# A change to a kernel

A Trainium2 kernel in raw Bass. Each change is traced through the code before it is run; then its result is given, and at the end why.

## The inputs

From the reference program:

~~~python
D_MODEL = 1024
BATCH = 1
SEQ = 256
DEPTH = 2
N_MIXERS = 2
EPS = 1e-6
ML_H = 4
ML_DV = 2 * D_MODEL // ML_H
ML_DQK = ML_DV // 2
ML_QK = ML_H * ML_DQK
ML_V = ML_H * ML_DV
ML_PROJ = 2 * ML_QK + 2 * ML_V + 2 * ML_H
ML_CHUNK = 64
CONV_K = 4
DA_DH = 64
DA_DV = 2 * DA_DH
DA_H = D_MODEL // DA_DV
DA_QK = DA_H * 2 * DA_DH
DA_PROJ = 2 * DA_QK + DA_H * DA_DV
DA_EPS = 1e-5
Q_BLOCK = 128
N_GROUPS = 4
EXPERTS_PER_GROUP = 8
N_EXPERTS = N_GROUPS * EXPERTS_PER_GROUP
TOP_K_IN_GROUP = 2
D_EXPERT = D_MODEL // 4
TOK_BLOCK = 128
kernel_name = 'hybrid_mlstm_diffattn_hmoe'
_drawn_inputs = setup_inputs
def setup_inputs(seed: int = 0) -> dict:
    key = jax.random.key(seed)
    ks = jax.random.split(key, 32)
    n_a = (DEPTH + 1) // 2
    n_b = DEPTH // 2
    D = D_MODEL
    def nrm(k, shape, scale):
        return jax.random.normal(k, shape, jnp.float32) * scale
    return {
        'x': nrm(ks[0], (BATCH, SEQ, D), 1.0),
        'norm_mix': 1.0 + nrm(ks[1], (DEPTH, D), 0.01),
        'norm_ffn': 1.0 + nrm(ks[2], (DEPTH, D), 0.01),
        'ml_w_in': nrm(ks[3], (n_a, D, ML_PROJ), D ** -0.5),
        'ml_conv': nrm(ks[4], (n_a, CONV_K, 2 * ML_QK), 0.5),
        'ml_b_i': nrm(ks[5], (n_a, ML_H), 0.1),
        'ml_b_f': jnp.linspace(3.0, 6.0, ML_H)[None, :] + nrm(ks[6], (n_a, ML_H), 0.01),
        'ml_norm': 1.0 + nrm(ks[7], (n_a, ML_V), 0.01),
        'ml_w_out': nrm(ks[8], (n_a, ML_V, D), ML_V ** -0.5),
        'da_w_in': nrm(ks[9], (n_b, D, DA_PROJ), D ** -0.5),
        'da_lq1': nrm(ks[10], (n_b, DA_DH), 0.1),
        'da_lk1': nrm(ks[11], (n_b, DA_DH), 0.1),
        'da_lq2': nrm(ks[12], (n_b, DA_DH), 0.1),
        'da_lk2': nrm(ks[13], (n_b, DA_DH), 0.1),
        'da_norm': 1.0 + nrm(ks[14], (n_b, DA_DV), 0.01),
        'da_w_out': nrm(ks[15], (n_b, DA_H * DA_DV, D), (DA_H * DA_DV) ** -0.5),
        'moe_w_group': nrm(ks[16], (DEPTH, D, N_GROUPS), D ** -0.5),
        'moe_b_group': nrm(ks[17], (DEPTH, N_GROUPS), 0.01),
        'moe_w_expert': nrm(ks[18], (DEPTH, D, N_EXPERTS), D ** -0.5),
        'moe_b_expert': nrm(ks[19], (DEPTH, N_EXPERTS), 0.01),
        'moe_w_gu': nrm(ks[20], (DEPTH, N_EXPERTS, D, 2 * D_EXPERT), D ** -0.5),
        'moe_w_down': nrm(ks[21], (DEPTH, N_EXPERTS, D_EXPERT, D), D_EXPERT ** -0.5),
        'final_norm': 1.0 + nrm(ks[22], (D,), 0.01),
    }
def setup_inputs(seed=0):
    import zlib
    import numpy as np
    out = dict(_drawn_inputs(seed))
    spreads = {}
    factors = {'ml_b_i': 64.0,
     'ml_norm': 12.755,
     'da_lq1': 6.59,
     'da_norm': 31.059,
     'moe_b_group': 26.403,
     'moe_b_expert': 10.792,
     'final_norm': 30.831,
     'norm_ffn': 6.371}
    for name, (base, spread) in spreads.items():
        noise = np.random.default_rng([zlib.crc32(name.encode()), seed]).standard_normal(out[name].shape)
        drawn = base * np.exp(spread * noise) if base else spread * noise
        out[name] = __import__('jax').numpy.asarray(drawn.astype(out[name].dtype))
    for name, factor in factors.items():
        out[name] = (out[name] * factor).astype(out[name].dtype)
    return out
~~~

## The kernel

This version passes the check below. Parts that the changes do not touch are left out, as marked.

~~~python
import math
from collections import deque
from contextlib import ExitStack
import concourse.bass as bass
from concourse import mybir
F32 = mybir.dt.float32
F32R = mybir.dt.float32r
BF16 = mybir.dt.bfloat16
I32 = mybir.dt.int32
U32 = mybir.dt.uint32
ALU = mybir.AluOpType
ACT = mybir.ActivationFunctionType
AX_X = mybir.AxisListType.X
P = 128
D = 1024
T = 256
NT = T // P
DC = D // P
EPS = 1e-6
HM = 4
DQK = 256
DV = 512
QC = 2 * HM * DQK // P
VM = HM * DV
VC = VM // P
TAPS = 4
HA = 8
DH = 64
DVA = 128
DA_EPS = 1e-5
G = 4
EG = 8
E = G * EG
F = D // 4
LOGITS = G + E
TOP = 8
LG_W = E + TOP
BIG = 1e30
# ... lines 39 to 47 stand in the diff
AFTER = (2, 4, 6, 7)
DA_BLOCKS = (0, 2, 1, 3, 4, 5)
QK_BANK = (0, 2, 4, 4)
SCORES_AT = (3, 8, 12, 16, 18, 21, 24, 26)
TURN_AT = (8, 12, 16, 18, 21, 24, 26, 29)
VALUES_AT = (25, 27, 28, 30)
VALUE_BANK = (7, 7, 7, 7, 7, 0, 1, 2)
AHEAD = 3
NPOS = 2 * T
W_TOP = 128
XS = NPOS + W_TOP
UE = 3
U_ML_IN = 24
U_ML_OUT = 8
U_MOE = UE * 44
U_DA_IN = 12
U_DA_OUT = 4
U0_ML_OUT = U_ML_IN
U0_MOE0 = U0_ML_OUT + U_ML_OUT
U0_DA_IN = U0_MOE0 + U_MOE
U0_DA_OUT = U0_DA_IN + U_DA_IN
U0_MOE1 = U0_DA_OUT + U_DA_OUT
U_ALL = U0_MOE1 + U_MOE
# ... lines 71 to 77 stand in the diff
N_OVER = 12
PART_W = 32
COL_RUNS = ((0, 0, N_RANK), (32, 0, N_WIDE), (64, 0, 1))
N_RANKED = sum(hi - lo for _, lo, hi in COL_RUNS)
C_RANKED = N_KEPT
C_OVER = C_RANKED + N_RANKED
N_COL = C_OVER + N_OVER
N_PICK = N_COL - N_KEPT
def ranked_column(base, rank):
    at = C_RANKED
    for b, lo, hi in COL_RUNS:
        if b == base and lo <= rank < hi:
            return at + rank - lo
        at += hi - lo
    raise ValueError((base, rank))
class Part:
    def __init__(self, slot, col, first):
        self.slot, self.col, self.first = slot, col, first
def slot_order():
    slots = [("kept", e) for e in range(N_KEPT)]
    over = 0
    for k, rank in enumerate(range(N_WIDE, N_RANK)):
        slots.append(("rank", rank))
        if k % 3 and over < N_OVER:
            slots.append(("over", over))
            over += 1
        if k % 5 == 1 and k < 15:
            slots.append(("rank", (1, 0, 2)[k // 5]))
    return slots
SLOTS = slot_order()
SLOT_COL = []
PARTS = []
LAST_PART = []
for _slot, (_kind, _k) in enumerate(SLOTS):
    if _kind == "kept":
        _own = [_k]
    elif _kind == "over":
        _own = [C_OVER + _k]
    else:
        _own = [ranked_column(_b, _k) for _b, _lo, _hi in COL_RUNS if _lo <= _k < _hi]
    SLOT_COL.append(_own[0])
    for _n, _col in enumerate(_own):
        PARTS.append(Part(_slot, _col, _n == 0))
    LAST_PART.append(len(PARTS) - 1)
N_SLOT = len(SLOTS)
UNITS_IN_ORDER = [(0, 0), (0, 1)]
for _slot in range(1, N_SLOT):
    UNITS_IN_ORDER += [(_slot, 0), (_slot, 1), (_slot - 1, 2)]
UNITS_IN_ORDER.append((N_SLOT - 1, 2))
UNIT_OF = {_own: _n for _n, _own in enumerate(UNITS_IN_ORDER)}
N_PART = len(PARTS)
COLS_MADE = 7 + P // PART_W * (2 + len(COL_RUNS)) + len(COL_RUNS)
OVER_PART = min(_n for _n, _part in enumerate(PARTS) if _part.col >= C_OVER)
def place_units():
    free = deque(range(RING))
    last = [None] * (RING + SPARE)
    places, prior = [], []
    for u in range(U_ALL):
        layer = 0 if u < U0_DA_IN else 1
        n = u - (U0_MOE0, U0_MOE1)[layer]
        if u in (U0_DA_IN, U0_DA_OUT):
            free = deque(p for p in free if p < RING)
        if 0 <= n < U_MOE and n in SPARE_AT[layer]:
# ... lines 141 to 147 stand in the diff
    return places, prior
PLACE, PRIOR = place_units()
NTH = [PLACE[:_u].count(_p) + 1 for _u, _p in enumerate(PLACE)]
RANK, CNT, CUM, LEFT, FROM, CAP, OVER, OVER_FROM, UNITS, BEFORE = range(1, 11)
C_CONV = 0
C_MLN = TAPS * QC
C_DAN = C_MLN + VC
N_COLS = C_DAN + 1
def program(nc, x, norm_mix, norm_ffn, ml_w_in, ml_conv, ml_b_i, ml_b_f, ml_norm, ml_w_out,
            da_w_in, da_lq1, da_lk1, da_lq2, da_lk2, da_norm, da_w_out,
            moe_w_group, moe_b_group, moe_w_expert, moe_b_expert, moe_w_gu, moe_w_down,
            final_norm, out):
    with ExitStack() as ctx:
        def sb(name, shape, dt=F32):
            return ctx.enter_context(nc.sbuf_tensor(name, shape, dt))
        def sem(name):
# ... lines 164 to 171 stand in the diff
        qkT = big[:, 0:QC * T].rearrange("p (c t) -> p c t", c=QC)
        v_sb = big[:, 4096:8192].rearrange("p (i v) -> p i v", i=NT)
        og = big[:, 8192:12288].rearrange("p (i v) -> p i v", i=NT)
        vA = big[:, 4096:6144].rearrange("p (i v) -> p i v", i=NT)
        Xs = big[:, 0:DC * XS].rearrange("p (c s) -> p c s", c=DC)
# ... lines 177 to 185 stand in the diff
        sT = wk[:, 1536:2304].rearrange("p (b n) -> p b n", b=2)
# ... lines 187 to 192 stand in the diff
        a_sb = wk[0:64, 768:1024].rearrange("p (b f) -> p b f", b=2)
        gr = wk[0:HM, 0:8 * T].rearrange("h (r t) -> h r t", t=T)
        hitT = sb("hitT", [P, 2, T], F32R)
        rel = sb("rel", [P, N_COL])
        rank_of = sb("rank_of", [E, N_RANKED])
        pick = sb("pick", [E, N_PICK])
        keys = wk[0:E, 1408:1440]
        keys_t = wk[0:E, 1440:1472]
        per_expert = sb("per_expert", [E, 16])
        kept_row = sb("kept_row", [E, E])
        kept_col = sb("kept_col", [E, 1])
        over_from = sb("over_from", [E, 8])
        over_no = sb("over_no", [E, N_OVER])
        col_cnt = sb("col_cnt", [P, N_COL])
        col_pos = sb("col_pos", [P, N_COL])
        first_at = sb("first_at", [1, N_COL], I32)
        expert_of = sb("expert_of", [1, N_COL], I32)
# ... lines 210 to 215 stand in the diff
        neg_ts = sb("neg_ts", [P, P])
        ident_b = sb("ident_b", [P, P], BF16)
        neg_qk = sb("neg_qk", [P, P], BF16)
        att_r = sb("att_r", [P, HA, 4])
        ones = sb("ones", [P, 1])
        ones_b = sb("ones_b", [P, P], BF16)
        earlier_b = sb("earlier_b", [P, P], BF16)
        earlier = sb("earlier", [E, E])
        expert_col = sb("expert_col", [E, 1])
        warm_in = sb("warm_in", [P, 1])
        warm_out = sb("warm_out", [P, 1])
        par_rows = sb("par_rows", [N_COLS, P])
        par = sb("par", [P, N_COLS])
        g_mix = sb("g_mix", [P, 2, DC])
        g_ffn = sb("g_ffn", [P, 2, DC])
        w_gate = sb("w_gate", [P, DC, 2 * HM])
        wg_h = wh[:, 2:4, :].rearrange("p b (k m) -> p (b k) m", m=P)
        wg_l = wl[:, 2:4, :].rearrange("p b (k m) -> p (b k) m", m=P)
        xnh = xTh[:, :, :].rearrange("p c t -> p (c t)").rearrange("p (i d) -> p i d", i=NT)
        xnl = xTl[:, :, :].rearrange("p c t -> p (c t)").rearrange("p (i d) -> p i d", i=NT)
        g_fin = big[:, SPARE_COL[0]:SPARE_COL[0] + D]
        hit = wh[:, 2:4, :]
        hit_1 = wl[:, 2:4, :]
        yh = wh[:, 0, :]
        yl = wl[:, 0, :]
        gT = wk[0:2 * HM, 2048:2048 + T]
        b_i = sb("b_i", [HM, 1])
        b_f = sb("b_f", [HM, 1])
        w_rout = sb("w_rout", [P, 2, DC, LOGITS])
        b_rout = sb("b_rout", [P, 2, NT, LOGITS])
        lam_s = sb("lam_s", [P, 8])
        st = sb("st", [P, 64])
        gc = sb("gc", [P, NT, 2 * HM])
        lg = sb("lg", [P, NT, LG_W])
        expert_no = sb("expert_no", [P, E])
        group_no = sb("group_no", [P, E])
        top = sb("top", [P, 2, NT, TOP])
        top_at = sb("top_at", [P, 2, NT, TOP], U32)
        rt = wk[:, 1024:1024 + 6 * NT * E].rearrange("p (n i e) -> p n i e", n=6, i=NT)
        asg = wk[:, 1472:1472 + NT * E // 2].bitcast(BF16).rearrange("p (i e) -> p i e", i=NT)
        zeros = sb("zeros", [P, E])
        rank_w = sb("rank_w", [P, E])
        ps = ctx.enter_context(nc.psum_tensor("ps", [P, 8, 512], F32))
        unit_loaded = [sem(f"unit_loaded{i}") for i in range(RING + SPARE)]
# ... lines 260 to 263 left out
        gu_mm = sem("gu_mm")
        sg_ready = sem("sg_ready")
        upper_copied = sem("upper_copied")
        pre_added = sem("pre_added")
        a_ready = sem("a_ready")
        a_T = sem("a_T")
        aT_ready = sem("aT_ready")
        y_mm = sem("y_mm")
        yh_made = sem("yh_made")
        yl_made = sem("yl_made")
        hitT_made = sem("hitT_made")
        put_mm = sem("put_mm")
        cnt_mm = sem("cnt_mm")
        pick_ready = sem("pick_ready")
        cols_mm = sem("cols_mm")
        experts_known = sem("experts_known")
        firsts_known = sem("firsts_known")
        units_known = sem("units_known")
        before_mm = sem("before_mm")
        over_picked = sem("over_picked")
        over_mm = sem("over_mm")
        over_known = sem("over_known")
        gates_known = sem("gates_known")
        pos_known = sem("pos_known")
        pos_mm = sem("pos_mm")
        wrow_mm = sem("wrow_mm")
        wrow_copied = sem("wrow_copied")
        small_split = sem("small_split")
        wg_zero = sem("wg_zero")
        xh_ready = sem("xh_ready")
        xl_ready = sem("xl_ready")
        gates_sel = sem("gates_sel")
        gates_copied = sem("gates_copied")
        pads_zero = sem("pads_zero")
        cols_made = sem("cols_made")
        asg_ready = sem("asg_ready")
# ... lines 300 to 305 stand in the diff
        g_mix_loaded = sem("g_mix_loaded")
        w_gate_loaded = sem("w_gate_loaded")
        conv_tap = sem("conv_tap")
        act_warm = sem("act_warm")
        warm_ready = sem("warm_ready")
        out_made = sem("out_made")
        res_T = sem("res_T")
        xrT_dve = sem("xrT_dve")
        xrT_act = sem("xrT_act")
        rms_ready = sem("rms_ready")
        xnh_ready = sem("xnh_ready")
        xnl_ready = sem("xnl_ready")
        par_loaded = sem("par_loaded")
        consts_loaded = sem("consts_loaded")
        tables_made = sem("tables_made")
        pool_step = sem("pool_step")
        par_T = sem("par_T")
        par_ready = sem("par_ready")
        act_step = sem("act_step")
        dve_step = sem("dve_step")
        squares = sem("squares")
        ms_ready = sem("ms_ready")
        root_ready = sem("root_ready")
        xn_ready = sem("xn_ready")
        xn_T = sem("xn_T")
        gates_mm = sem("gates_mm")
        gates_read = sem("gates_read")
        gate_exp = sem("gate_exp")
        gate_pre = sem("gate_pre")
        gate_rows = sem("gate_rows")
        gate_emt = sem("gate_emt")
        gate_cols_mm = sem("gate_cols_mm")
        gate_cols = sem("gate_cols")
        rows_bcast = sem("rows_bcast")
        conv_done = sem("conv_done")
        qk_ready = sem("qk_ready")
# ... lines 342 to 344 left out
        wt_ready = sem("wt_ready")
        s_ready = sem("s_ready")
        pv_mm = sem("pv_mm")
        hsq = sem("hsq")
        hms = sem("hms")
        hroot = sem("hroot")
        y_ready = sem("y_ready")
        y_T = sem("y_T")
        yh_ready = sem("yh_ready")
        yl_ready = sem("yl_ready")
        diag_ready = sem("diag_ready")
        res_done = sem("res_done")
        log_mm = sem("log_mm")
        gneg = sem("gneg")
        gsum = sem("gsum")
        ediff = sem("ediff")
        eexp = sem("eexp")
        lam_p = sem("lam_p")
        lam_e = sem("lam_e")
        asc_mm = sem("asc_mm")
        asc_max = sem("asc_max")
        aex = sem("aex")
        aw_ready = sem("aw_ready")
        aw_T = sem("aw_T")
        awT_ready = sem("awT_ready")
        apv = sem("apv")
        apv_read = sem("apv_read")
        att_sq = sem("att_sq")
        g_fin_loaded = sem("g_fin_loaded")
        out_ready = sem("out_ready")
        out_stored = sem("out_stored")
        wm_in = ml_w_in[0].rearrange("(p c) n -> p c n", c=DC)
        wd_in = da_w_in[0].rearrange("(p c) n -> p c n", c=DC)
        wm_out = ml_w_out[0].rearrange("(c p) n -> p c n", p=P)
        wd_out = da_w_out[0].rearrange("(c p) n -> p c n", p=P)
        def unit(u):
# ... lines 381 to 386 stand in the diff
        def unit_is_there(eng, u):
            eng.wait_ge(loaded(u), 16 * NTH[u])
# ... lines 389 to 395 stand in the diff
            else:
                sp.wait_ge(pv_mm, HM)
        def slot_free(sp, u):
            old = PRIOR[u]
            layer = 0 if u < U0_DA_IN else 1
            n = u - (U0_MOE0, U0_MOE1)[layer]
            if n in SPARE_AT[layer]:
                spare_free(sp, layer, SPARE_AT[layer].index(n))
            if old is None:
                return
            for stage, u0, n in MIX:
                if u0 <= old < u0 + n:
                    sp.wait_ge(l_made, 4 * (SPLIT0[stage] + old - u0 + 1))
                    return
            layer = 0 if old < U0_DA_IN else 1
            slot, k = UNITS_IN_ORDER[old - (U0_MOE0, U0_MOE1)[layer]]
            sp.wait_ge(gu_mm if k < 2 else y_mm, layer * N_PART + LAST_PART[slot] + 1)
        @block.sync
        def _(sp):
            def load(u, src, shape):
                slot_free(sp, u)
                dst = unit(u).rearrange("p (c n) -> p c n", c=shape)
                sp.dma_start(dst, src).then_inc(loaded(u), 16)
            def load_in(u0, w, blocks, u_block=0):
                for n, nb in enumerate(blocks):
                    for k in range(2):
                        load(u0 + 2 * (u_block + n) + k, w[:, 4 * k:4 * k + 4, nb * CH:(nb + 1) * CH], 4)
            def load_out(u0, w, units):
                for k in range(units):
                    load(u0 + k, w[:, 2 * k:2 * k + 2, :], 2)
            def moe(layer):
                gu = moe_w_gu[layer].rearrange("e (p c) f -> e p c f", c=DC)
                dn = moe_w_down[layer].rearrange("e (c p) n -> e p c n", c=2)
                u0 = (U0_MOE0, U0_MOE1)[layer]
                chosen = {}
                for n, (slot, j) in enumerate(UNITS_IN_ORDER):
# ... lines 432 to 437 left out
                    if j == 0:
                        if kind == "rank":
                            sp.wait_ge(experts_known, layer + 1)
                        else:
                            sp.wait_ge(over_known, layer + 1)
                        at = SLOT_COL[slot]
                        chosen[slot] = (sp.value_load(expert_of[0:1, at:at + 1], min_val=0, max_val=E - 1),
                                        sp.value_load(used[0:1, at:at + 1], min_val=0, max_val=1))
                    e, any_left = chosen[slot]
                    slot_free(sp, u)
                    src = gu[bass.ds(e, 1), :, 4 * j:4 * j + 4, :] if j < 2 else dn[bass.ds(e, 1), :, :, :]
                    sp.dma_start(unit(u).rearrange("p (c n) -> p c n", c=src.shape[2]),
                                 src.rearrange("e p c f -> p (e c) f"), cond=any_left).then_inc(loaded(u), 16)
            for i in range(NT):
                sp.dma_start(xres[:, i, :], x[0, i * P:(i + 1) * P, :]).then_inc(x_loaded, 16)
            sp.dma_start(g_mix[:], norm_mix.rearrange("l (p c) -> p l c", c=DC)).then_inc(g_mix_loaded, 16)
            sp.dma_start(w_gate[:], wm_in[:, :, U_ML_IN // 2 * 512:]).then_inc(w_gate_loaded, 16)
            load_in(0, wm_in, range(RING // 2))
            sp.dma_start(b_i[:], ml_b_i.rearrange("o h -> h o")).then_inc(consts_loaded, 16)
            sp.dma_start(b_f[:], ml_b_f.rearrange("o h -> h o")).then_inc(consts_loaded, 16)
            sp.dma_start(g_ffn[:], norm_ffn.rearrange("l (p c) -> p l c", c=DC)).then_inc(consts_loaded, 16)
            for layer in range(2):
                sp.dma_start(w_rout[:, layer, :, E:], moe_w_group[layer].rearrange("(p c) g -> p c g", c=DC)).then_inc(consts_loaded, 16)
                sp.dma_start(w_rout[:, layer, :, 0:E], moe_w_expert[layer].rearrange("(p c) g -> p c g", c=DC)).then_inc(consts_loaded, 16)
                for i in range(NT):
                    sp.dma_start(b_rout[:, layer, i, E:], moe_b_group[layer:layer + 1, :].to_broadcast([P, G])).then_inc(consts_loaded, 16)
                    sp.dma_start(b_rout[:, layer, i, 0:E], moe_b_expert[layer:layer + 1, :].to_broadcast([P, E])).then_inc(consts_loaded, 16)
            for n, src in enumerate((da_lq1, da_lk1, da_lq2, da_lk2)):
                sp.dma_start(lam_in[:, n, :], src.to_broadcast([P, DH])).then_inc(consts_loaded, 16)
            load_in(0, wm_in, range(RING // 2, U_ML_IN // 2), RING // 2)
# ... lines 468 to 472 left out
            last = max(u for u in range(U_ALL) if PLACE[u] == RING)
            slot, k = UNITS_IN_ORDER[last - U0_MOE1]
            sp.wait_ge(gu_mm if k < 2 else y_mm, N_PART + LAST_PART[slot] + 1)
            sp.dma_start(g_fin, final_norm.rearrange("(o d) -> o d", o=1).to_broadcast([P, D])).then_inc(g_fin_loaded, 16)
            for i in range(NT):
                sp.wait_ge(out_ready, i + 1)
                sp.dma_start(out[0, i * P:(i + 1) * P, :], xn[:, i, :]).then_inc(out_stored, 16)
            sp.wait_ge(out_stored, 16 * NT)
        @block.gpsimd
        def _(pool):
# ... lines 483 to 487 left out
            def done(ins):
                steps[0] += 1
                ins.then_inc(pool_step, 1)
                pool.wait_ge(pool_step, steps[0])
# ... lines 492 to 524 left out
            table(nc.gpsimd.memset(kept_row[:, 0:N_KEPT], float(KEPT_W)))
            table(nc.gpsimd.memset(kept_col[:], 0.0))
            table(nc.gpsimd.memset(kept_col[0:N_KEPT, :], float(KEPT_W)))
            table(nc.gpsimd.iota(over_from[:], [[32, 8]], base=0, channel_multiplier=0, allow_small_or_imprecise_dtypes=True))
            table(nc.gpsimd.iota(over_no[:], [[1, N_OVER]], base=0, channel_multiplier=0, allow_small_or_imprecise_dtypes=True))
            for p0 in range(0, P, PART_W):
                table(nc.gpsimd.iota(rel[p0:p0 + PART_W, 0:N_KEPT], [[0, N_KEPT]], base=1, channel_multiplier=1,
# ... lines 532 to 543 left out
            for layer in range(2):
# ... lines 545 to 549 left out
                nc.gpsimd.memset(Xs[:, :, NPOS:XS], 0.0).then_inc(pads_zero, 1)
                nc.gpsimd.memset(w_row[:, :, NPOS:XS], 0.0).then_inc(pads_zero, 1)
        @block.scalar
        def _(act):
# ... lines 554 to 571 left out
            def evac_T(n, g_col):
                for c in range(DC):
                    act.wait_ge(xn_T, 2 * n + c // 2 + 1)
                    nc.scalar.mul(xTh[:, c, :], ps[:, 4 + c // 2, c % 2 * T:(c % 2 + 1) * T], g_col[:, c:c + 1]).then_inc(xh_ready, 1)
# ... lines 576 to 583 left out
            def output(u0, ch0, chunks, T0, n, g_cols):
                def pair(b):
                    act.wait_ge(y_T, T0 // 2 + b + 1)
                    for c in (2 * b, 2 * b + 1):
                        nc.scalar.mul(xTh[:, c % DC, :], ps[:, 4 + b % 4, c % 2 * T:(c % 2 + 1) * T], g_cols(c)).then_inc(yh_ready, 1)
# ... lines 589 to 610 left out
            def ml_after(nb, k):
                c = 4 * nb + k
                if nb < 4:
# ... lines 614 to 617 left out
                    nc.scalar.mul(conv_u[:, c % 2, :], ps[:, c % 8, 0:T], w).then_inc(conv_tap, 1)
                if 0 < c <= QC:
                    act.wait_ge(conv_done, c)
                    nc.scalar.activation(qkT[:, c - 1, :], conv_u[:, (c - 1) % 2, :], ACT.Silu).then_inc(qk_ready, 1)
# ... lines 622 to 667 left out
            def experts(layer, first_two):
                n0 = layer * N_PART
                def window(n, at=None):
# ... lines 671 to 673 left out
                    if n == N_KEPT:
# ... lines 675 to 677 left out
                    if at is None:
                        at = act.value_load(first_at[0:1, part.col:part.col + 1], min_val=0, max_val=XS - PART_W)
                    nc.scalar.copy(xw[:, n % 2, :, :], Xs[:, :, bass.ds(at, PART_W)]).then_inc(xw_ready, 1)
# ... lines 681 to 702 left out
            def moe(layer):
                n = 2 * layer + 1
                warm(ACT.Sqrt)
                for i in range(NT):
# ... lines 707 to 713 left out
                    nc.scalar.mul(xnh[:, i, :], xres[:, i, :], st[:, 6 + i:7 + i]).then_inc(xnh_ready, 1)
# ... lines 715 to 723 left out
                first_two = [act.value_load(first_at[0:1, part.col:part.col + 1], min_val=0, max_val=XS - PART_W) for part in PARTS[0:2]]
                for c in range(0, DC, 2):
                    act.wait_ge(gath_mm, DC * layer + c + 1)
# ... lines 727 to 732 left out
            def da_after(nb, k):
                act.wait_ge(chunk_used, 4 * SPLIT0["da_in"] + 8 * (nb + 1))
                nc.scalar.copy(qkT[:, 4 * DA_BLOCKS[nb] + k, :], ps[:, QK_BANK[nb] + k // 2, k % 2 * T:(k % 2 + 1) * T]).then_inc(qk_ready, 1)
# ... lines 736 to 750 left out
            def head_squares(h):
# ... lines 752 to 754 left out
                for i in range(NT):
                    sq = nc.scalar.activation(conv_u[:, i, 0:DVA], og[:, i, h * DVA:(h + 1) * DVA], ACT.Square,
# ... lines 757 to 802 left out
        def _(dve):
            steps = [0]
            def done(ins):
                steps[0] += 1
                ins.then_inc(dve_step, 1)
                dve.wait_ge(dve_step, steps[0])
            def norm(n):
                for i in range(NT):
                    dve.wait_ge(squares, NT * n + i + 1)
                    nc.vector.tensor_scalar(st[:, 2 + i:3 + i], st[:, i:i + 1], 1.0 / D, EPS, ALU.mult, ALU.add).then_inc(ms_ready, 1)
# ... lines 813 to 820 left out
            def evac_T(n, g_col):
                for c in range(DC):
                    if c % 2 == 0:
                        dve.wait_ge(xh_ready, DC * (n // 2) + c + 2)
                    nc.vector.scalar_tensor_tensor(out=xTl[:, c, :], in0=ps[:, 4 + c // 2, c % 2 * T:(c % 2 + 1) * T],
# ... lines 826 to 834 left out
            def output(u0, ch0, chunks, T0, n, g_cols):
                def pair(b):
                    dve.wait_ge(yh_ready, T0 + 2 * b + 2)
                    for c in (2 * b, 2 * b + 1):
                        nc.vector.scalar_tensor_tensor(out=xTl[:, c % DC, :], in0=ps[:, 4 + b % 4, c % 2 * T:(c % 2 + 1) * T],
# ... lines 840 to 859 left out
            def low_rows(layer, i):
                dve.wait_ge(xnh_ready, NT * layer + i + 1)
                nc.vector.scalar_tensor_tensor(out=xnl[:, i, :], in0=xres[:, i, :], scalar=st[:, 6 + i:7 + i], in1=xnh[:, i, :].bitcast(F32),
                                               op0=ALU.mult, op1=ALU.subtract).then_inc(xnl_ready, 1)
            def router_input(layer, chunks_done):
# ... lines 865 to 868 left out
                def mean_square(i):
                    dve.wait_ge(squares, NT * n + i + 1)
                    nc.vector.tensor_scalar(st[:, 2 + i:3 + i], st[:, i:i + 1], 1.0 / D, EPS, ALU.mult, ALU.add).then_inc(ms_ready, 1)
# ... lines 872 to 906 left out
            nc.vector.tensor_copy(gT, ps[0:2 * HM, 7, 0:T]).then_inc(gates_copied, 1)
            def ml_after(nb, k):
# ... lines 909 to 911 left out
                u = conv_u[:, c % 2, :]
                src = ps[:, c % 8, 0:T]
                dve.wait_ge(conv_tap, c + 1)
                for tap in range(TAPS - 2, -1, -1):
                    lag = TAPS - 1 - tap
                    w = par[:, C_CONV + tap * QC + c:C_CONV + tap * QC + c + 1]
                    ins = nc.vector.scalar_tensor_tensor(out=u[:, lag:T], in0=src[:, 0:T - lag], scalar=w,
                                                         in1=u[:, lag:T], op0=ALU.mult, op1=ALU.add)
# ... lines 920 to 923 left out
            for nb in range(12):
# ... lines 925 to 940 left out
                if nb == 6:
                    dve.wait_ge(gates_sel, 1)
                    nc.vector.tensor_scalar(gr[:, 0, :], ps[0:HM, 7, 0:T], b_i[:, 0:1], None, ALU.add).then_inc(gates_read, 1)
                    nc.vector.tensor_scalar(gr[:, 4, :], ps[0:HM, 7, T:2 * T], b_f[:, 0:1], None, ALU.add).then_inc(gates_read, 1)
# ... lines 945 to 961 left out
            for h in range(HM):
                R = ps[:, h // 2, (h % 2) * T:(h % 2 + 1) * T]
                nc.vector.tensor_tensor(wT[:, h, 0:P], R[:, 0:P], neg_ts[:], ALU.add)
                nc.vector.tensor_copy(wT[:, h, P:T], R[:, P:T])
                nc.vector.tensor_tensor(wT[:, h, T:T + P], R[:, P:T], neg_ts[:], ALU.add).then_inc(dm_ready, 1)
# ... lines 967 to 1033 left out
            def experts(layer):
# ... lines 1035 to 1037 left out
                    nc.vector.tensor_tensor(pre, ps[0:64, 4 + n % 2, 0:256], upper, ALU.add).then_inc(pre_added, 1)
                def activated(n):
                    dve.wait_ge(sg_ready, n0 + n + 1)
                    if n >= 2:
                        dve.wait_ge(a_T, n0 + n - 1)
                    nc.vector.tensor_tensor(a_sb[:, n % 2, :], sg_sb, pre[:, 128:256], ALU.mult).then_inc(a_ready, 1)
                def a_turned(n):
                    at = dve.value_load(first_at[0:1, PARTS[n].col:PARTS[n].col + 1], min_val=0, max_val=XS - PART_W)
                    if n == 0:
                        dve.wait_ge(wrow_mm, layer + 1)
                        nc.vector.tensor_copy(w_row[:, 0, 0:NPOS], ps[:, 0, :]).then_inc(wrow_copied, 1)
                        dve.wait_ge(wrow_copied, layer + 1)
                    if n >= 2:
                        dve.wait_ge(y_mm, n0 + n - 1)
                    dve.wait_ge(a_T, n0 + n + 1)
                    nc.vector.tensor_tensor(aT[:, n % 2, :, :], ps[:, 6, 0:2 * PART_W].rearrange("p (k s) -> p k s", k=2),
                                            w_row[:, :, bass.ds(at, PART_W)].to_broadcast([P, 2, PART_W]), ALU.mult).then_inc(aT_ready, 1)
                def put_rows(n):
                    part = PARTS[n]
                    if n >= 2:
                        dve.wait_ge(put_mm, n0 + n - 1)
                    mine = col_pos[:, part.col:part.col + 1]
                    done(nc.vector.tensor_scalar(hitT[:, n % 2, :], pos_row[:, 0, :], mine, None, ALU.is_equal))
                    nc.vector.scalar_tensor_tensor(out=hitT[:, n % 2, :], in0=pos_row[:, 1, :], scalar=mine, in1=hitT[:, n % 2, :].bitcast(F32),
                                                   op0=ALU.is_equal, op1=ALU.add).then_inc(hitT_made, 1)
                def y_low(n):
                    dve.wait_ge(yh_made, n0 + n + 1)
                    nc.vector.tensor_tensor(yl[:, 0:8 * PART_W], ps[:, 7, 0:8 * PART_W], yh[:, 0:8 * PART_W].bitcast(F32),
                                            ALU.subtract).then_inc(yl_made, 1)
                for n in range(N_PART):
                    if n:
                        a_turned(n - 1)
                    added(n)
                    if n:
                        put_rows(n - 1)
                    activated(n)
# ... lines 1074 to 1080 stand in the diff
                        y_low(n - 1)
                a_turned(N_PART - 1)
                put_rows(N_PART - 1)
                y_low(N_PART - 1)
            def moe(layer):
                dve.wait_ge(rms_ready, NT * (layer + 1))
                for i in range(NT):
                    dve.wait_ge(log_mm, NT * layer + i + 1)
                    done(nc.vector.scalar_tensor_tensor(out=lg[:, i, 0:LOGITS], in0=ps[:, i, 0:LOGITS], scalar=st[:, 6 + i:7 + i],
                                                        in1=b_rout[:, layer, i, :], op0=ALU.mult, op1=ALU.add))
                def top_values(k, vals):
                    for i in range(NT):
                        last = nc.vector.max(top[:, k, i, :], vals[:, i, :])
                        if i < NT - 1:
                            last = done(last)
                    done(last)
                    for i in range(NT):
                        last = nc.vector.max_index(top_at[:, k, i, :], top[:, k, i, :], vals[:, i, :])
                        if i < NT - 1:
                            last = done(last)
                    done(last)
                def place(k, n, width):
                    return top_at[:, k, :, n:n + 1].to_broadcast([P, NT, width])
                def for_both(row):
                    return row[:].rearrange("p (o e) -> p o e", o=1).to_broadcast([P, NT, E])
                m32 = rt[:, 2, :, :]
                top_values(0, lg[:, :, E:LG_W])
                nc.vector.tensor_scalar(st[:, 18:20], top[:, 0, :, 0], -1.0, None, ALU.mult).then_inc(gneg, 1)
                done(nc.vector.tensor_tensor(m32, for_both(group_no), place(0, 0, E), ALU.not_equal))
                done(nc.vector.scalar_tensor_tensor(out=m32, in0=m32, scalar=-BIG, in1=lg[:, :, 0:E], op0=ALU.mult, op1=ALU.add))
                top_values(1, m32)
                for k in range(2):
                    last = nc.vector.tensor_tensor(rt[:, 3 + k, :, :], for_both(expert_no), place(1, k, E), ALU.is_equal)
                    if k == 0:
                        last = done(last)
                done(last)
# ... lines 1117 to 1132 left out
                for i in range(NT):
                    done(nc.vector.tensor_scalar(hit_1[:, i, :], iota, st[:, 56 + i:57 + i], None, ALU.is_equal))
                    nc.vector.scalar_tensor_tensor(out=hit[:, i, :], in0=iota, scalar=st[:, 58 + i:59 + i], in1=hit_1[:, i, :].bitcast(F32),
# ... lines 1136 to 1138 left out
                kept = slice(0, N_KEPT)
# ... lines 1140 to 1159 left out
                for c in range(1, DC, 2):
                    dve.wait_ge(gath_mm, DC * layer + c + 1)
# ... lines 1162 to 1252 left out
        def _(pe):
# ... lines 1254 to 1257 left out
            def input_T(n):
                if n:
                    pe.wait_ge(res_done, 4 * n)
                for i in range(NT):
                    pe.wait_ge(xn_ready, NT * (n // 2) + i + 1)
                    for c in range(DC):
                        col = (c % 2) * T + i * P
                        mm = pe.transpose(ps[:, 4 + c // 2, col:col + P], xn[:, i, c:D:DC], ident[:])
# ... lines 1266 to 1278 left out
            def project_T(ch0, nb, n):
                for c in range(DC):
# ... lines 1281 to 1284 left out
                    for cc in range(4):
                        mm = split_mm(ps[:, (nb % 2) * 4 + cc, 0:T], w_chunk(ch, slice(cc * P, (cc + 1) * P)),
# ... lines 1287 to 1295 left out
            def output(layer, ch0, chunks, T0, to_T, before):
                def pair(b):
                    if b >= 4:
                        pe.wait_ge(yl_ready, T0 + 2 * b - 6)
                    for c in (2 * b, 2 * b + 1):
                        before(c)
                        for i in range(NT):
                            mm = to_T(ps[:, 4 + b % 4, c % 2 * T + i * P:c % 2 * T + (i + 1) * P], c, i)
# ... lines 1304 to 1316 left out
                for i in range(NT):
                    for half in range(2):
# ... lines 1319 to 1328 left out
                        elif half == 0:
                            turn_residual(layer, 0)
            def turn_residual(layer, i):
                pe.wait_ge(res_done, 8 * layer + 2 * (i + 1))
                for c in range(DC):
                    mm = pe.transpose(ps[:, 4 + 2 * i + c // 4, c % 4 * P:(c % 4 + 1) * P], xres[:, i, c:D:DC], ident[:])
# ... lines 1335 to 1339 left out
            for c in range(DC):
                mm = split_mm(ps[:, 7, 0:T], (wg_h[:, c, :], wg_l[:, c, :]), (xTh[:, c, :], xTl[:, c, :]), c == 0, c == DC - 1)
            mm.then_inc(gates_mm, 1)
            def gate_parts():
# ... lines 1344 to 1350 left out
                for h in range(HM):
                    mm = pe.matmul(ps[:, h // 2, (h % 2) * T:(h % 2 + 1) * T], ident[0:HM, h:h + 1].to_broadcast([HM, P]), gr[:, 1, :], start=True, stop=True)
                mm.then_inc(rows_bcast, 1)
                pe.wait_ge(qk_ready, QC)
            def scores(h):
                if h >= 2:
                    pe.wait_ge(s_ready, h - 1)
                for s in range(2):
                    for c in range(2):
                        q, k = qkT[:, 2 * h + c, s * P:T], qkT[:, QC // 2 + 2 * h + c, s * P:(s + 1) * P]
                        mm = pe.matmul(ps[:, 2 + h % 2, s * T:s * T + T - s * P], k, q, start=(c == 0), stop=(c == 1))
                mm.then_inc(sc_mm, 1)
            for nb in range(12):
# ... lines 1364 to 1380 left out
                if nb == 5:
                    pe.wait_ge(conv_done, 16)
                    for g in range(2):
                        mm = pe.matmul(ps[0:HM, 7, g * T:(g + 1) * T], ident[0:2 * HM, g * HM:(g + 1) * HM], gT, start=True, stop=True)
# ... lines 1385 to 1412 left out
            def experts(layer):
                n0, u0 = layer * N_PART, (U0_MOE0, U0_MOE1)[layer]
                opened = set()
                def gate_up(n):
# ... lines 1417 to 1420 left out
                    for c in range(DC):
# ... lines 1422 to 1425 left out
                        for h in range(2):
                            q = c % 2 * 2 + h
                            mm = pe.matmul(ps[32 * q:32 * (q + 1), 4 + n % 2, 0:256], xw[:, n % 2, c, :], cols[:, h, :, :],
# ... lines 1429 to 1445 left out
                def down(n):
# ... lines 1447 to 1453 left out
                    for k in range(2):
                        for r in range(4):
                            mm = pe.matmul(ps[32 * r:32 * (r + 1), 7, 0:256], aT[:, n % 2, k, :], unit(u)[:, k * D + r * 256:k * D + (r + 1) * 256],
                                           start=(k == 0), stop=(k == 1), tile_position=(0, 32 * r))
                    mm.then_inc(y_mm, 1)
                def gate_row():
                    pe.wait_ge(gates_known, layer + 1)
                    for i in range(NT):
                        pe.matmul(ps[:, 0, :], st[:, 24 + i:25 + i].to_broadcast([P, P]), hit_1[:, i, :].bitcast(F32), start=(i == 0), stop=False)
                        mm = pe.matmul(ps[:, 0, :], st[:, 30 + i:31 + i].to_broadcast([P, P]), hit[:, i, :].bitcast(F32), start=False, stop=(i == NT - 1))
# ... lines 1464 to 1472 left out
                def position_row():
                    pe.wait_ge(pos_known, layer + 1)
                    for k in range(2):
                        for i in range(NT):
                            mm = pe.matmul(ps[:, 2, k * T + i * P:k * T + (i + 1) * P], st[:, 56 + 2 * k + i:57 + 2 * k + i].to_broadcast([P, P]), ident[:],
# ... lines 1478 to 1486 left out
                    if n == 1:
                        over_columns()
                    if n == 2:
                        pe.wait_ge(over_known, layer + 1)
                    if 0 < n <= N_PART:
                        turn_a(n - 1)
                    if n >= 2:
                        put(n - 2)
                    if 0 < n <= N_PART:
                        down(n - 1)
            def idle_products(n):
                for _ in range(n):
                    pe.matmul(ps[:, 7, 0:P], ident[:], ident[:], start=True, stop=True)
            def moe(layer):
                def logits(i, lo, hi):
                    for c in range(lo, hi):
                        if c == 0:
                            pe.wait_ge(xrT_dve, NT * layer + i + 1)
                        if c == 4:
                            pe.wait_ge(xrT_act, NT * layer + i + 1)
                        mm = pe.matmul(ps[:, i, 0:LOGITS], xrT[:, c, i * P:(i + 1) * P], w_rout[:, layer, c, :], start=(c == 0), stop=(c == DC - 1))
                    if hi == DC:
                        mm.then_inc(log_mm, 1)
                pe.wait_ge(small_split, 2)
                logits(0, 0, 4)
                turn_residual(layer, 1)
                logits(0, 4, DC)
                logits(1, 0, DC)
                idle_products(10)
                pe.wait_ge(asg_ready, layer + 1)
                pe.matmul(ps[:, 3, 0:E], ones_b[:], asg[:, 0, :], start=True, stop=False)
                pe.matmul(ps[:, 3, 0:E], ones_b[:], asg[:, 1, :], start=False, stop=True).then_inc(cnt_mm, 1)
                pe.matmul(ps[:, 5, 0:2 * E], earlier_b[:], asg.rearrange("p i e -> p (i e)"), start=True, stop=False, skip_group_check=True)
                pe.matmul(ps[:, 5, E:2 * E], ones_b[:], asg[:, 0, :], start=False, stop=True, skip_group_check=True).then_inc(rank_mm, 1)
                idle_products(8)
                for i in range(NT):
# ... lines 1523 to 1529 stand in the diff
                        mm = pe.matmul(ps[:, c, :], xnl[:, i, c:D:DC], hit[:, i, :], start=False, stop=(i == NT - 1))
                    mm.then_inc(gath_mm, 1)
                pe.wait_ge(pick_ready, layer + 1)
                pe.wait_ge(xs_dve, 4 * layer + 1)
                pe.matmul(ps[:, 1, 0:N_RANKED], per_expert[:, FROM:FROM + 1].to_broadcast([E, P]), pick[:, 0:N_RANKED], start=True, stop=True)
                pe.matmul(ps[:, 1, 64:64 + N_RANKED], per_expert[:, LEFT:LEFT + 1].to_broadcast([E, P]), pick[:, 0:N_RANKED], start=True, stop=True)
                pe.matmul(ps[0:1, 1, 128:128 + N_RANKED], expert_col[:], pick[:, 0:N_RANKED], start=True, stop=True).then_inc(cols_mm, 1)
                pe.wait_ge(xs_act, 4 * layer + 4)
                pe.wait_ge(xs_dve, 4 * layer + 4)
                experts(layer)
            moe(0)
            input_T(2)
            def a_scores(h):
                pe.wait_ge(qk_ready, QC + 8 + 8 * (h // 4))
                if h >= 2:
                    pe.wait_ge(aex, 4 * (h - 1))
                for i in range(NT):
                    for c in range(2):
                        bank = ps[:, 2 - 2 * (h % 2) + c, :]
                        lo, hi = i * P, (2 * i + 1) * P
                        part = slice(c * DH, (c + 1) * DH)
                        pe.matmul(bank[:, lo:hi], qkT[part, h, i * P:(i + 1) * P], qkT[part, HA + h, 0:(i + 1) * P],
                                  start=True, stop=False, skip_group_check=True)
                        mm = pe.matmul(bank[:, hi - P:hi], ident_b[:], neg_qk[:], start=False, stop=True, skip_group_check=True)
                mm.then_inc(asc_mm, 1)
            def turn_probs(h):
                pe.wait_ge(aw_ready, 2 * h + 2)
                if h:
                    pe.wait_ge(awT_ready, h)
                for n in range(3):
                    mm = pe.transpose(ps[:, 6, n * P:(n + 1) * P], ew[:, h % 2, 0, n * P:(n + 1) * P], ident[:])
                mm.then_inc(aw_T, 1)
            def values(h):
                pe.wait_ge(awT_ready, h + 1)
                if 0 < h and VALUE_BANK[h] == VALUE_BANK[h - 1]:
# ... lines 1565 to 1570 left out
            def project_half_banks(nb, c):
# ... lines 1572 to 1575 left out
                for cc in range(4):
                    dst = ps[:, QK_BANK[nb] + cc // 2, cc % 2 * T:(cc % 2 + 1) * T]
# ... lines 1578 to 1617 left out
def kernel(**inputs):
# ... lines 1619 to 1623 left out
    for name in _INS:
        a = _np.ascontiguousarray(inputs[name])
        arrays[f"in_{name}_dram"] = a
        args.append(nc.dram_tensor(f"in_{name}_dram", a.shape, mybir.dt.from_np(a.dtype), kind="ExternalInput").ap())
    args.append(nc.dram_tensor("out_0_dram", (1, T, D), F32, kind="ExternalOutput").ap())
# ... lines 1629 to 1631 left out
~~~

## The check

Each version is built for the chip and then run in the instruction-level simulator with its race detector on. The run must end, and the outputs must be finite and agree with the reference within bounds. A version can fail by a data race, a semaphore race, a deadlock, NaN or inf, wrong values, a read of memory that it has not written, or a refusal by the build. The simulator fills memory that was never written with NaN and refuses most reads of bytes that still belong to an earlier tile.

## Change 1, to the kernel above

~~~diff
--- before.py
+++ after.py
@@ -39,9 +39,10 @@
 LAMBDA_INIT = 0.8 - 0.6 * math.exp(-0.3 * 1)
 UNIT = 2048
 RING = 14
-SPARE = 2
-SPARE_COL = (5120, 7168)
-SPARE_AT = ((6, 10), (10, 11))
+SPARE_COL = (5120, 7168, 9216)
+ROUNDED, RESIDUAL = len(SPARE_COL), len(SPARE_COL) + 1
+SPARE = RESIDUAL + 1
+SPARE_AT = ((6, 10, 11, 17, 18), (10, 11, 12, 17, 18))
 CH = 512
 BUFS = 4
 ML_FIRST = 2
@@ -71,7 +72,7 @@
 SPLIT0 = {"ml_in": 0, "ml_out": U_ML_IN}
 SPLIT0["da_in"] = U_ML_IN + U_ML_OUT
 SPLIT0["da_out"] = SPLIT0["da_in"] + U_DA_IN
-N_KEPT = 6
+N_KEPT = 7
 KEPT_W = 32
 N_WIDE = 3
 N_RANK = E - N_KEPT
@@ -141,7 +142,8 @@
             p = RING + SPARE_AT[layer].index(n)
         else:
             p = free.popleft()
-        free.append(p)
+        if p - RING < ROUNDED:
+            free.append(p)
         places.append(p)
         prior.append(last[p])
         last[p] = u
@@ -164,8 +166,10 @@
             return ctx.enter_context(nc.semaphore(name))
         ring = sb("ring", [P, RING, UNIT])
         xres = sb("xres", [P, NT, D])
+        x_at = -(-nc.sbuf_base // 32) * 32
         xTh = sb("xTh", [P, DC, T], F32R)
         xTl = sb("xTl", [P, DC, T], F32R)
+        x_units = nc.alloc_sbuf_tensor_at("x_units", [P, 2, UNIT], F32, offset=x_at)
         wh = sb("wh", [P, BUFS, CH], F32R)
         wl = sb("wl", [P, BUFS, CH], F32R)
         big = sb("big", [P, 12 * 1024])
@@ -177,9 +181,7 @@
         xrT = big[:, 0:2048].rearrange("p (c t) -> p c t", c=DC)
         sq_out = big[:, 2048:3072]
         xn = big[:, 6144:8192].rearrange("p (i d) -> p i d", i=NT)
-        w_row = big[:, 9216:9216 + XS].rearrange("p (o s) -> p o s", o=1)
-        pos_row = big[:, 9856:9856 + 2 * T].rearrange("p (k t) -> p k t", k=2)
-        xw = big[:, 11264:11776].rearrange("p (b c s) -> p b c s", b=2, c=DC)
+        w_row = big[:, 11264:11264 + XS].rearrange("p (o s) -> p o s", o=1)
         wk = sb("wk", [P, 2304])
         wT = wk[:, 0:4 * 384].rearrange("p (h n) -> p h n", h=HM)
         ew = wk[:, 0:4 * 384].rearrange("p (b c n) -> p b c n", b=2, c=2)
@@ -187,6 +189,7 @@
         awT = [big[:, 6144 + 384 * h:6528 + 384 * h] for h in range(5)] + [big[:, 9216:9600], big[:, 9600:9984], big[:, 11264:11648]]
         diag = wk[:, 0:2 * HM * P].rearrange("p (h i t) -> p h i t", h=HM, i=NT)
         aT = wk[:, 0:128].rearrange("p (b k s) -> p b k s", b=2, k=2)
+        xw = wk[:, 1504:2016].rearrange("p (b c s) -> p b c s", b=2, c=DC)
         upper = wk[0:64, 128:384]
         pre = wk[0:64, 384:640]
         sg_sb = wk[0:64, 640:768]
@@ -210,6 +213,7 @@
         used = sb("used", [1, N_COL], I32)
         conv_u = sb("conv_u", [P, 2, T])
         iota = conv_u[:, :, :].rearrange("p b t -> p (b t)")
+        pos_row = conv_u
         lam_in = wk[:, 0:4 * DH].rearrange("p (n k) -> p n k", n=4)
         lam_x = wk[:, 4 * DH:6 * DH].rearrange("p (n k) -> p n k", n=2)
         ident = sb("ident", [P, P])
@@ -300,6 +304,7 @@
         rank_mm = sem("rank_mm")
         hit_ready = sem("hit_ready")
         gath_mm = sem("gath_mm")
+        rounded_used = sem("rounded_used")
         xs_act = sem("xs_act")
         xs_dve = sem("xs_dve")
         x_loaded = sem("x_loaded")
@@ -381,6 +386,8 @@
             p = PLACE[u]
             if p < RING:
                 return ring[:, p, :]
+            if p - RING >= ROUNDED:
+                return x_units[:, p - RING - ROUNDED, :]
             return big[:, SPARE_COL[p - RING]:SPARE_COL[p - RING] + UNIT]
         def loaded(u):
             return unit_loaded[PLACE[u]]
@@ -389,7 +396,12 @@
         block = ctx.enter_context(nc.Block())
         MIX = [("ml_in", 0, U_ML_IN), ("ml_out", U0_ML_OUT, U_ML_OUT), ("da_in", U0_DA_IN, U_DA_IN), ("da_out", U0_DA_OUT, U_DA_OUT)]
         def spare_free(sp, layer, spare):
-            if spare:
+            if spare == ROUNDED:
+                sp.wait_ge(xnl_ready, NT * (layer + 1))
+                sp.wait_ge(rounded_used, layer + 1)
+            elif spare == RESIDUAL:
+                sp.wait_ge(gath_mm, DC * (layer + 1))
+            elif spare:
                 sp.wait_ge(y_T, VC // 2 + HA // 2 * layer)
             elif layer:
                 sp.wait_ge(apv, HA)
@@ -1074,7 +1086,7 @@
                     if n == 0:
                         over_pick(layer)
                         dve.wait_ge(pos_mm, layer + 1)
-                        done(nc.vector.tensor_copy(pos_row, ps[:, 2, :].rearrange("p (k t) -> p k t", k=2)))
+                        done(nc.vector.tensor_copy(pos_row[:], ps[:, 2, :].rearrange("p (k t) -> p k t", k=2)))
                     if n == 1:
                         columns(3, layer, C_OVER, N_COL, over_mm, over_known)
                     if n:
@@ -1523,7 +1535,8 @@
                     pe.wait_ge(hit_ready, 2 * layer + i + 1)
                     pe.wait_ge(xnh_ready, NT * layer + i + 1)
                     for c in range(DC):
-                        pe.matmul(ps[:, c, :], xnh[:, i, c:D:DC], hit[:, i, :], start=(i == 0), stop=False)
+                        mm = pe.matmul(ps[:, c, :], xnh[:, i, c:D:DC], hit[:, i, :], start=(i == 0), stop=False)
+                mm.then_inc(rounded_used, 1)
                 pe.wait_ge(xnl_ready, NT * (layer + 1))
                 for c in range(DC):
                     for i in range(NT):
~~~

### Trace

1. The hunks, in order.
- Constants: `SPARE_COL` gains 9216, `ROUNDED=3`, `RESIDUAL=4`, `SPARE=5`, and `SPARE_AT` has five entries per layer.
- `N_KEPT` goes from 6 to 7.
- `place_units`: places 17 and 18 are not returned to `free`.
- `x_units` [P,2,2048] is laid at `x_at`, over `xTh`/`xTl`.
- `w_row` moves to big 11264:11904, and the big views of `pos_row` and `xw` go.
- `xw` moves to wk 1504:2016.
- `pos_row = conv_u`.
- Semaphore `rounded_used` is new.
- `unit()` maps the two new places.
- `spare_free` has two new branches.
- The `pos_row[:]` copy changes form.
- PE increments `rounded_used` after the rounded gather products.

2. Address of `x_units`. `ring` takes 14*2048*4 = 114688 bytes per partition and `xres` 8192, both multiples of 32. `x_at` is read after `xres` and before `xTh`. `xTh` is 8*256*4 = 8192 bytes, as is `xTl`, and `x_units` is 16384. Row 0 is therefore exactly `xTh` and row 1 exactly `xTl`. `wh` is allocated after both and is not reached. The printed code does not show how `alloc_sbuf_tensor_at` treats an overlap; the call carries an explicit offset, and its purpose is such an alias. A small build risk stays.

3. Slot numbers, layer 0. U0_MOE0 = 32. Units n=0..5 take the ring places of u=18..23. n=6 takes place 14, and n=7,8,9 take those of u=24,25,26. n=10,11 take places 15,16; n=12..16 take those of u=27..31; n=17,18 take 17,18. n=19 takes the place of n=0. All eight ml_out places are used before any expert unit is recycled. Places 14..16 go back to `free` and are dropped at U0_DA_IN, leaving 14 ring places.
Layer 1: n=0..9 follow da_in 2..11, n=10,11,12 take 14,15,16, n=13..16 follow da_out 0..3, then 17,18, and n=19 follows n=0. `NTH` counts 17 and 18 as 1 and 2, so PE waits 16 and 32.

4. Can SP block for ever at n=17? Slot s has its j=0 unit at 2+3(s-1), so n=17 is (6,0), n=18 is (6,1), n=19 is (5,2) and n=20 is (7,0). With seven kept slots, none of n=17,18 needs a register for a chosen expert. Their waits are `xnl_ready` 2(layer+1), `rounded_used` layer+1 and `gath_mm` 8(layer+1). All come from routing and gather, before `experts(layer)`, and no printed wait there needs a MoE unit. n=19 waits for `gu_mm` of slot 0, whose units are n=0,1 and already issued. n=23 follows n=4, which is (0,2), and needs `y_mm` 1; that down product has its unit too. No cycle.

5. Do those waits cover every reader of `xTh`? `xnh` is read by PE in `mm = pe.matmul(ps[:, c, :], xnh[:, i, c:D:DC], ...)` for i=0,1, and by DVE in `low_rows`. `mm.then_inc(rounded_used, 1)` sits at the indentation of `for i`, so it fires once per layer, on i=1, c=7. The Trainium skill's tensor engine page says matmuls complete in program order, so that increment covers the 16 products. `xnl_ready` at 2(layer+1) covers both `low_rows` reads. Older mixer reads of `xTh` precede on PE, and the DVE ones precede `xnl_ready` on DVE. ACT's write of `xnh` precedes PE's read through `xnh_ready`. Closed for row 0.

6. Row 1: `xnl` is last read in the second gather loop, c=7, i=1, and `mm.then_inc(gath_mm, 1)` gives 8 per layer, matching DC*(layer+1). An intermediate value is not enough, and the full count is what is waited for.

7. Are the units consumed before the next writer? After layer 0, `xTh`/`xTl` are rewritten by `evac_T` of the attention input, behind `xn_T`. PE increments that after all of `experts(0)`, where slot 6's units were read. In layer 1 the DMA also waits through PRIOR on the old unit's `gu_mm`. Ordered.

8. Spare column 9216:11264. In layer 0 it lies in `og` (8192:12288), still read until its transposes. The branch waits `y_T` 8+0, i.e. all eight pairs of 16 chunks. In layer 1 it covers `awT[5]`, `awT[6]` (9216:9984) and `og` i=1 (10240:11264). The wait is `y_T` 8+4 = 12, all pairs; the `values` products precede those transposes on PE. The old tenants `w_row` and `pos_row` have left. During experts, is another view of big there? `Xs` ends at 5120, `xn` at 8192, and `g_fin` takes 5120:6144. None.

9. `w_row` at 11264:11904 stays inside 12288. It overlaps the old `xw`, now gone, and `awT[7]` at 11264:11648. DVE copies the row after `wrow_mm`, later on PE than every values product. Pool's pad memset now hits 11776:11904: `og` i=1, column 1536, chunk 12 in layer 0, where formerly it hit i=0 of the same chunk. One transpose pair covers both i. In layer 1 that range is outside `awT` and the used `og`. Pool's waits are left out, so only this equality of chunk can be set down.

10. `xw` in wk 1504:2016. `rt` is 1024:1408, `keys` 1408:1440, `keys_t` 1440:1472, and `asg` 1472:1504. The next column is 1504, so nothing of routing is touched; aT to `a_sb` stay below 1024. `sT` (1536:2304) belongs to the mLSTM, whose `pv_mm` products lie far before on PE. `ew` reaches 1536, overlapping 32 columns. Attention writes it after `asc_mm`, behind all `gate_up` reads, and its transposes precede layer 1's gather, which ACT awaits before copying windows. Size 2*8*32 = 512 matches.

11. `pos_row = conv_u` also holds `iota`. Within a layer DVE reads `iota` for `hit_1` and `hit`, then writes `pos_row` only in `experts`, n=0, after `pos_mm`; both are DVE and PE's gather wait lies between. `done(...)` waits for completion, so `put_rows` sees it. Who restores `iota` for layer 1? `head_squares` already writes `conv_u[:, i, 0:DVA]` in attention, so a correct layer 1 `iota` has to follow that, and attention follows the last `put_rows`. The Pool lines are left out; an `iota` made earlier would already be clobbered. ACT's `experts` lines show no conv_u use, though some are left out.

12. `N_KEPT=7`: N_RANK=25, N_RANKED=25+3+1=29, C_OVER=36, N_COL=48, N_PICK=41. `slot_order`: 7 kept, 22 ranks, 3 wide ranks, 12 overs (14 chances with k%3 nonzero) give 44 slots, so U_MOE=132 holds. Parts are 7+29+12=48. Does the PSUM row fit? Columns 0:29, 64:93, 128:157 of bank 1 are disjoint. `kept_col[0:7]` starts at partition 0. Part 9 is the first over part, after `over_known`. Expert 6 now has a kept column of 32; tokens beyond the kept and ranked columns go to the 12 over pieces, and 512 assignments leave room.

13. Resources: four more semaphores stay under the 256 on the core, of which some are reserved. No SBUF growth. `pos_row[:]` against a [P,2,256] PSUM view matches.

14. Weighing: no fault found. The riskiest new access is the DMA into `xTh` at n=17, closed by `sp.wait_ge(rounded_used, layer + 1)` with `xnl_ready`. Left over are Pool's unseen waits, the alias allocation and the over capacity. The forecast is a pass.

Verdict before the run: it passes the check (chance of passing: 82 in 100).

### Result

The version passed the check. It also gave the right result on a Trainium2 chip.

## Why change 1 passed

A near version failed with a data race:

~~~text
RaceCondition: Single-core race (core 0)
WRITE(x_units_49) without proper synchronization with prior op READ(xTh) which is DVE instruction #322, but this WRITE is only synchronized with DVE instructions through #321. The current op is SDMA packets on HWDGE queue of SP (qSPDynamicHW) engines 0,1,2,3,4,5,6,7,8,9,10,11,12,13,14,15 (#72 on engine 0).
[cut]
~~~

From that version to this one:

~~~diff
--- before.py
+++ after.py
@@ -398,4 +398,5 @@
         def spare_free(sp, layer, spare):
             if spare == ROUNDED:
+                sp.wait_ge(xnl_ready, NT * (layer + 1))
                 sp.wait_ge(rounded_used, layer + 1)
             elif spare == RESIDUAL:
~~~

The easiest break is the load of layer unit n=17 into row 0 of `x_units`, whose bytes are `xTh`, viewed as `xnh`. Two engines read them late: PE in `mm = pe.matmul(ps[:, c, :], xnh[:, i, c:D:DC], ...)`, and DVE in `low_rows`, through `in1=xnh[:, i, :].bitcast(F32)`. `rounded_used` is raised by PE after its last rounded product. PE waits for `hit_ready` and `xnh_ready` before those products, and only afterwards for `xnl_ready`. So `rounded_used` says nothing about the last `low_rows` read.

`sp.wait_ge(xnl_ready, NT * (layer + 1))` closes this, since `low_rows` raises `xnl_ready` on the reading instruction itself, twice a layer. The near version lacks only that line. Its message names `WRITE(x_units_49)` against a DVE read of `xTh`, #322, ordered only through #321. That is likely the i=1 `low_rows`, with #321 an earlier DVE instruction covered through `hit_ready`; the message prints neither source line.

Row 1 needs only `gath_mm` at `DC * (layer + 1)`: its last readers are PE products, which come after PE's wait on `xnl_ready`. The deciding rule, that a write must wait for every engine that reads the old bytes, comes from the message and the code.

The trace in hindsight. The forecast was right. Step 5 decided it: it listed both readers of `xnh`, PE and DVE's `low_rows`, and paired each with its own semaphore. The near run bears out that the DVE wait is needed. Step 9 rested on Pool's left-out waits, step 11 on the left-out `iota` lines, and step 4 on the left-out choice for kept slots. Step 2's alias allocation and step 12's room for over pieces were guesses. The pass settles that the build accepts the alias and that these paths hold for the tested inputs; the chip run gave the right result too. Other routing counts were not run.

To carry over. When a DMA is given the bytes of a buffer that several engines read, list each engine's last read and check that the issuing queue's waits cover every one; a semaphore raised by one reader covers another only if that reader first waited for it.
